# Rescheduling the softmax, probability-transpose and spectrum-product steps across the Scalar and Vector streams of each channel chunk

A Trainium2 kernel in raw Bass, reviewed for correctness before it was run.

## The reference

~~~python
import math
import numpy as np
import jax
import jax.numpy as jnp
from jax import lax
D_MODEL = 2048
BATCH = 1
SEQ = 256
DEPTH = 1
N_META = 16
GRID_W = 64
C_HY = 1024
HY_ORDER = 2
HY_EMB = 33
HY_HID = 64
SHORT_K = 3
C_FN = 1024
FN_GROUPS = 4
C_NA = 1024
NA_HEADS = 16
NA_HEAD_DIM = C_NA // NA_HEADS
NA_KH_MAX = 8
NA_KW = 16
NA_QB = 16
NA_KU = 32
N_BRANCH = 3
EPS = 1e-6
NEG_INF = -1e30
SPLIT_SIZES = ((HY_ORDER + 1) * C_HY, C_HY, C_FN, C_FN, 3 * C_NA, C_NA, N_BRANCH * D_MODEL)
N_IN = sum(SPLIT_SIZES)
kernel_name = 'hybrid_hyena_fnet_natten_encoder'
def rmsnorm(x, g):
    xf = x.astype(jnp.float32)
    y = xf * lax.rsqrt(jnp.mean(xf * xf, axis=-1, keepdims=True) + EPS)
    return (y * g.astype(jnp.float32)).astype(x.dtype)
def short_conv(x, w, b):
    L = x.shape[1]
    p = SHORT_K // 2
    xp = jnp.pad(x, ((0, 0), (p, p), (0, 0)))
    y = xp[:, 0:L] * w[0]
    for j in range(1, SHORT_K):
        y = y + xp[:, j:j + L] * w[j]
    return y + b
def hyena_filters(L, w1, b1, w2, b2, w3, b3, w4, freq, decay):
    f32 = jnp.float32
    t = jnp.linspace(0.0, 1.0, L, dtype=f32)[:, None]
    bands = (HY_EMB - 1) // 2
    w = 2.0 * math.pi * jnp.arange(L, dtype=f32)[:, None] / L
    f = jnp.linspace(1e-4, bands - 1, bands, dtype=f32)[None, :]
    z = jnp.concatenate([t, jnp.cos(f * w), -jnp.sin(f * w)], axis=-1)
    fr = freq.astype(f32)
    h = jnp.sin(fr * (z @ w1.astype(f32) + b1.astype(f32)))
    h = jnp.sin(fr * (h @ w2.astype(f32) + b2.astype(f32)))
    h = jnp.sin(fr * (h @ w3.astype(f32) + b3.astype(f32)))
    h = (h @ w4.astype(f32)).reshape(L, HY_ORDER, 2, C_HY)
    h = h * jnp.exp(-t[:, :, None, None] * jnp.abs(decay.astype(f32)))
    hf = h[:, :, 0]
    hb = h[:, :, 1]
    k = jnp.concatenate([hf, jnp.zeros((1, HY_ORDER, C_HY), f32), hb[1:][::-1]], axis=0)
    return jnp.fft.rfft(k, axis=0)
def fftconv(v, kf, skip):
    L = v.shape[1]
    vf = jnp.fft.rfft(v.astype(jnp.float32), n=2 * L, axis=1)
    y = jnp.fft.irfft(vf * kf[None], n=2 * L, axis=1)[:, :L]
    return y + v.astype(jnp.float32) * skip.astype(jnp.float32)
def hyena_mixer(u, x1, x2, kf, skip):
    z = fftconv(u, kf[:, 0], skip[0])
    z = x1.astype(jnp.float32) * z
    z = fftconv(z, kf[:, 1], skip[1])
    z = x2.astype(jnp.float32) * z
    return z.astype(u.dtype)
def fourier_mixer(xb):
    B, L, C = xb.shape
    xg = xb.astype(jnp.float32).reshape(B, L, FN_GROUPS, C // FN_GROUPS)
    y = jnp.fft.fft2(xg, axes=(1, 3), norm='ortho').real
    return y.reshape(B, L, C).astype(xb.dtype)
def na_tables(rows):
    kh = min(NA_KH_MAX, rows)
    rs = np.clip(np.arange(rows) - kh // 2, 0, rows - kh)
    cs = np.clip(np.arange(GRID_W) - NA_KW // 2, 0, GRID_W - NA_KW)
    ncb = GRID_W // NA_QB
    cu = np.clip(np.arange(ncb) * NA_QB - NA_KW // 2, 0, GRID_W - NA_KU)
    col_idx = cu[:, None] + np.arange(NA_KU)[None, :]
    qcol = np.arange(ncb)[:, None] * NA_QB + np.arange(NA_QB)[None, :]
    kcol = col_idx[:, None, :]
    qcs = cs[qcol][:, :, None]
    mask = (kcol >= qcs) & (kcol < qcs + NA_KW)
    dc_idx = np.clip(kcol - qcol[:, :, None] + NA_KW - 1, 0, 2 * NA_KW - 2)
    return kh, rs, col_idx, mask, dc_idx
def neighborhood_attention(q, k, v, rpb, meta_bias):
    B, Lt, _ = q.shape
    n = Lt - N_META
    rows = n // GRID_W
    kh, rs, col_idx, mask, dc_idx = na_tables(rows)
    H, dh = NA_HEADS, NA_HEAD_DIM
    scale = dh ** -0.5
    f32 = jnp.float32
    def heads(t):
        return t.reshape(B, Lt, H, dh).transpose(0, 2, 1, 3)
    qh, kh_, vh = heads(q), heads(k), heads(v)
    q_m, k_m, v_m = qh[:, :, :N_META], kh_[:, :, :N_META], vh[:, :, :N_META]
    def grid(t):
        return t[:, :, N_META:].reshape(B, H, rows, GRID_W, dh)
    q_g, k_g, v_g = grid(qh), grid(kh_), grid(vh)
    mb = meta_bias.astype(f32)
    rpb32 = rpb.astype(f32)
    s_m = jnp.einsum('bhqd,bhmd->bhqm', q_m, k_m).astype(f32) * scale + mb[None, :, None, :]
    o_m = jnp.einsum('bhqm,bhmd->bhqd', jax.nn.softmax(s_m, axis=-1).astype(v.dtype), v_m)
    ncb = GRID_W // NA_QB
    def row(args):
        q_r, r, r0 = args
        kb = lax.dynamic_slice_in_dim(k_g, r0, kh, axis=2)[:, :, :, col_idx]
        vb = lax.dynamic_slice_in_dim(v_g, r0, kh, axis=2)[:, :, :, col_idx]
        qb = q_r.reshape(B, H, ncb, NA_QB, dh)
        s_g = jnp.einsum('bhnqd,bhrnkd->bhnqrk', qb, kb).astype(f32) * scale
        dr = r0 + jnp.arange(kh, dtype=jnp.int32) - r + (NA_KH_MAX - 1)
        bias = jnp.take(rpb32, dr, axis=1)[:, :, dc_idx]
        s_g = s_g + bias.transpose(0, 2, 3, 1, 4)[None]
        s_g = jnp.where(mask[:, :, None, :], s_g, NEG_INF)
        s_x = jnp.einsum('bhnqd,bhmd->bhnqm', qb, k_m).astype(f32) * scale + mb[None, :, None, None, :]
        s = jnp.concatenate([s_g.reshape(B, H, ncb, NA_QB, kh * NA_KU), s_x], axis=-1)
        p = jax.nn.softmax(s, axis=-1).astype(v.dtype)
        p_g = p[..., :kh * NA_KU].reshape(B, H, ncb, NA_QB, kh, NA_KU)
        p_x = p[..., kh * NA_KU:]
        o = jnp.einsum('bhnqrk,bhrnkd->bhnqd', p_g, vb) + jnp.einsum('bhnqm,bhmd->bhnqd', p_x, v_m)
        return o.reshape(B, H, GRID_W, dh)
    o_rows = lax.map(row, (jnp.moveaxis(q_g, 2, 0), jnp.arange(rows, dtype=jnp.int32),
                           jnp.asarray(rs, dtype=jnp.int32)))
    o_g = jnp.moveaxis(o_rows, 0, 2).reshape(B, H, n, dh)
    o = jnp.concatenate([o_m, o_g], axis=2)
    return o.transpose(0, 2, 1, 3).reshape(B, Lt, C_NA)
def mixer_layer(h, norm_g, w_in, conv_w, conv_b, w1, b1, w2, b2, w3, b3, w4, freq, decay, skip,
                rpb, meta_bias, w_a, w_b, w_c, w_out):
    L = h.shape[1]
    xn = rmsnorm(h, norm_g)
    z = xn @ w_in
    idx = [int(i) for i in np.cumsum(SPLIT_SIZES)[:-1]]
    hy_in, hy_gate, fn_in, fn_gate, qkv, na_gate, merge = jnp.split(z, idx, axis=-1)
    hy_in = short_conv(hy_in, conv_w, conv_b)
    u, x1, x2 = jnp.split(hy_in, HY_ORDER + 1, axis=-1)
    kf = hyena_filters(L, w1, b1, w2, b2, w3, b3, w4, freq, decay)
    y_a = hyena_mixer(u, x1, x2, kf, skip) * jax.nn.silu(hy_gate)
    y_b = fourier_mixer(fn_in) * jax.nn.silu(fn_gate)
    q, k, v = jnp.split(qkv, 3, axis=-1)
    y_c = neighborhood_attention(q, k, v, rpb, meta_bias) * jax.nn.silu(na_gate)
    g_a, g_b, g_c = jnp.split(jax.nn.sigmoid(merge), N_BRANCH, axis=-1)
    m = g_a * (y_a @ w_a) + g_b * (y_b @ w_b) + g_c * (y_c @ w_c)
    return h + m @ w_out
def setup_inputs(seed: int = 0) -> dict:
    key = jax.random.key(seed)
    ks = jax.random.split(key, 24)
    def nrm(k, shape, std):
        return std * jax.random.normal(k, shape, jnp.float32)
    L = SEQ + N_META
    decay0 = jnp.linspace(math.log(1e-2) / 1.5, math.log(1e-2) / 0.3, C_HY, dtype=jnp.float32)
    return {
        'x': nrm(ks[0], (BATCH, SEQ, D_MODEL), 1.0),
        'meta_tokens': nrm(ks[1], (N_META, D_MODEL), 1.0),
        'norm_g': 1.0 + nrm(ks[2], (DEPTH, D_MODEL), 0.02),
        'w_in': nrm(ks[3], (DEPTH, D_MODEL, N_IN), D_MODEL ** -0.5),
        'hy_conv_w': nrm(ks[4], (DEPTH, SHORT_K, (HY_ORDER + 1) * C_HY), SHORT_K ** -0.5),
        'hy_conv_b': nrm(ks[5], (DEPTH, (HY_ORDER + 1) * C_HY), 0.02),
        'hy_flt_w1': nrm(ks[6], (DEPTH, HY_EMB, HY_HID), HY_EMB ** -0.5),
        'hy_flt_b1': nrm(ks[7], (DEPTH, HY_HID), 0.1),
        'hy_flt_w2': nrm(ks[8], (DEPTH, HY_HID, HY_HID), HY_HID ** -0.5),
        'hy_flt_b2': nrm(ks[9], (DEPTH, HY_HID), 0.1),
        'hy_flt_w3': nrm(ks[10], (DEPTH, HY_HID, HY_HID), HY_HID ** -0.5),
        'hy_flt_b3': nrm(ks[11], (DEPTH, HY_HID), 0.1),
        'hy_flt_w4': nrm(ks[12], (DEPTH, HY_HID, HY_ORDER * 2 * C_HY), 0.5 * L ** -0.5),
        'hy_flt_freq': 1.0 + nrm(ks[13], (DEPTH, HY_HID), 0.1),
        'hy_decay': jnp.broadcast_to(decay0, (DEPTH, HY_ORDER, 2, C_HY)) + nrm(ks[14], (DEPTH, HY_ORDER, 2, C_HY), 0.1),
        'hy_skip': nrm(ks[15], (DEPTH, HY_ORDER, C_HY), 0.5),
        'na_rpb': nrm(ks[16], (DEPTH, NA_HEADS, 2 * NA_KH_MAX - 1, 2 * NA_KW - 1), 0.1),
        'na_meta_bias': nrm(ks[17], (DEPTH, NA_HEADS, N_META), 0.1),
        'w_branch_a': nrm(ks[18], (DEPTH, C_HY, D_MODEL), C_HY ** -0.5),
        'w_branch_b': nrm(ks[19], (DEPTH, C_FN, D_MODEL), C_FN ** -0.5),
        'w_branch_c': nrm(ks[20], (DEPTH, C_NA, D_MODEL), C_NA ** -0.5),
        'w_out': nrm(ks[21], (DEPTH, D_MODEL, D_MODEL), D_MODEL ** -0.5),
        'final_g': 1.0 + nrm(ks[22], (D_MODEL,), 0.02),
    }
def reference(x, meta_tokens, norm_g, w_in, hy_conv_w, hy_conv_b, hy_flt_w1, hy_flt_b1, hy_flt_w2,
              hy_flt_b2, hy_flt_w3, hy_flt_b3, hy_flt_w4, hy_flt_freq, hy_decay, hy_skip, na_rpb,
              na_meta_bias, w_branch_a, w_branch_b, w_branch_c, w_out, final_g):
    B = x.shape[0]
    meta = jnp.broadcast_to(meta_tokens[None].astype(x.dtype), (B, N_META, D_MODEL))
    h = jnp.concatenate([meta, x], axis=1)
    for i in range(DEPTH):
        h = mixer_layer(h, norm_g[i], w_in[i], hy_conv_w[i], hy_conv_b[i],
                        hy_flt_w1[i], hy_flt_b1[i], hy_flt_w2[i], hy_flt_b2[i], hy_flt_w3[i], hy_flt_b3[i],
                        hy_flt_w4[i], hy_flt_freq[i], hy_decay[i], hy_skip[i],
                        na_rpb[i], na_meta_bias[i], w_branch_a[i], w_branch_b[i], w_branch_c[i], w_out[i])
    return rmsnorm(h, final_g)[:, N_META:]
_drawn_inputs = setup_inputs
def setup_inputs(seed=0):
    import zlib
    import numpy as np
    out = dict(_drawn_inputs(seed))
    spreads = {}
    factors = {'norm_g': 4.802,
     'hy_conv_b': 3.776,
     'na_rpb': 50.936,
     'na_meta_bias': 173.157,
     'final_g': 22.656}
    for name, (base, spread) in spreads.items():
        noise = np.random.default_rng([zlib.crc32(name.encode()), seed]).standard_normal(out[name].shape)
        drawn = base * np.exp(spread * noise) if base else spread * noise
        out[name] = jnp.asarray(drawn.astype(out[name].dtype))
    for name, factor in factors.items():
        out[name] = (out[name] * factor).astype(out[name].dtype)
    return out
~~~

## The kernel before

This version passed the check below.

Parts that the change does not touch are left out, as marked.

~~~python
from contextlib import ExitStack
import math
import numpy as np
import concourse.bass as bass
from concourse import mybir
F32 = mybir.dt.float32
F32R = mybir.dt.float32r
ALU = mybir.AluOpType
ACT = mybir.ActivationFunctionType
D = 2048
L = 272
NM = 16
NG = L - NM
C = 1024
CC = 256
CH = C // CC
KT = D // 128
EPS = 1e-6
GRID_W = 64
KW = 16
HEADS = 16
HC = HEADS // CH
RPB_R, RPB_C = 15, 31
HID, EMB = 64, 33
FFT_N = 2 * L
HL = L // 2
TOK = [(NM, 128), (NM + 128, 128), (0, NM)]
BLOCKS = [("u", 0, L), ("q", 6 * C, NG), ("k", 7 * C, L), ("v", 8 * C, L), ("x1", C, L), ("x2", 2 * C, NG + 2),
          ("hgate", 3 * C, NG), ("fin", 4 * C, L), ("ngate", 9 * C, NG), ("fgate", 5 * C, NG)]
NBLK = len(BLOCKS)
S1 = 2 * NBLK
EARLY = 4
W2 = CH * S1
WB = 2 * CC
JW = D // WB
S2 = 18
W3 = W2 + JW * S2
NW = W3 + 4 * JW
FK = CC // 2 + 1
STACK = 64 + NM
BRANCHES = (1, 0, 2)
PLACE = (2, 0, 1)
NG_F = 2 * CH
TWO_PI = 2.0 * math.pi
MAGIC = 1.5 * 2.0 ** 23
BT = NM + 6 * GRID_W + NM
RPB_W = 5 * RPB_C + GRID_W
CLAMP = 3.1415925
BLOCK_AT = {name: i for i, (name, _, _) in enumerate(BLOCKS)}
LAST = CH - 1
# ... lines 51 to 61 left out
FPOS = np.concatenate([np.arange(256, L), np.arange(0, 256, 2), np.arange(1, 256, 2)])
FSTACK = 4 * 128 + 8 * NM
FWIDE = FSTACK + 4 * 128 + 2 * NM
# ... lines 65 to 136 left out
def build(nc, x, meta, w_stream, filt_in, sym_in, fch_in, ftok_in, net_in, negt_in, mask_in, ident_in, params_in, w4,
          decay, rpb, mbias, final_g, out):
    y_dram = nc.dram_tensor("branch_y", [3, 128, 2 * CH, NG], F32, kind="Internal").ap()
# ... lines 140 to 260 left out
    CW, CB, SK, NGC = 0, 72, 96, 112
    with ExitStack() as ctx:
        ps = ctx.enter_context(nc.psum_tensor("ps", [128, 8, 512], F32))
        def sem(name):
            return ctx.enter_context(nc.semaphore(name))
# ... lines 266 to 370 left out
        SMALL = 10
# ... lines 372 to 390 left out
        def _(pool):
# ... lines 392 to 439 left out
            pool.wait_ge(xt_mm, KT)
            nc.gpsimd.memset(y_hi[0:STACK, 2, :, :].rearrange("p r n -> p (r n)").bitcast(F32), 0.0).then_inc(zeroed, 1)
            load_filter(1)
            pool.wait_ge(kx_mm, 1)
# ... lines 444 to 448 left out
            for c in range(LAST):
# ... lines 450 to 452 left out
                pool.wait_ge(w4hi_done, 2 * c + 3)
                nc.gpsimd.tensor_tensor(w4_lo[:, :, :], w4s[:, :, :], w4_hi[:, :, :].bitcast(F32), ALU.subtract).then_inc(w4lo_done, 1)
                store_y(c, 0, ya_done)
                store_y(c, 2, yc_done)
# ... lines 457 to 478 left out
        PAIR, FORMER = pair_of()
        @block.tensor
        def _(pe):
# ... lines 482 to 506 left out
            def make_h4(g, tt):
                p, n = TOK[tt]
                bank = 6 + (tt == 1)
                if tt == 0:
                    pe.wait_ge(w4lo_done, g + 1)
                    if g:
                        pe.wait_ge(k_done, g)
                if tt == 1 and g:
                    pe.wait_ge(kf_evac, g)
                    if g % 2 == 0:
                        pe.wait_ge(o_done, g // 2 * HC)
# ... lines 518 to 582 left out
            def forward(f, bank):
                fp, fn = TOK[f]
                for ri in range(2):
# ... lines 586 to 589 left out
                    last = stacked(out_ap, sym_hi[0:STACK, rest:rest + fn], uT_hi[0:STACK, 2, :], False, True)
                last.then_inc(fwd_mm, 1)
            def forward_extra():
                for ri in range(2):
# ... lines 594 to 597 left out
                    last = stacked(wide_ap, sym_hi[0:STACK, rest:rest + 3 * NM], uT_hi[0:STACK, 2, :], False, True)
                last.then_inc(fwd_mm, 1)
            def inverse():
                for i in range(2):
# ... lines 602 to 618 left out
            def turn_p():
                for a in range(2):
# ... lines 621 to 625 left out
                    last = nc.tensor.transpose(ps[0:NM, 7, 128 * a:128 * a + 128], sco[:, a, m0:m0 + NM], ident[:, :])
                last.then_inc(pt_mm, 1)
            def attend(hh):
                out_ap = ps[:, 7, NG:2 * NG]
# ... lines 630 to 633 left out
                mm(out_ap, second, pT_hi[:, 1, :], start=False, stop=False)
                mm(out_ap, second, pT_lo[:, 1, :], start=False, stop=True).then_inc(pv_mm, 1)
            def fnet_channels(t, bank):
                p, n = TOK[t]
# ... lines 638 to 689 left out
            for c in range(CH):
                for t in range(S1):
# ... lines 692 to 728 left out
                    if t == 5:
                        pe.wait_ge(y_full, c * 6 + 1)
                        forward_extra()
                    if t == 7:
                        pe.wait_ge(proj_read, blocks_read(c, "k"))
                        pe.wait_ge(k_done, 2 * c + 2)
                        pe.wait_ge(kf_evac, 2 * c + 2)
                        scores(0)
                    if t == 8:
                        pe.wait_ge(p_done, c * HC + 1)
                        turn_p()
                        pe.wait_ge(proj_read, blocks_read(c, "v"))
                        pe.wait_ge(y_full, c * 6 + 3)
                        turn(v, 4)
                    if t == 9:
                        pe.wait_ge(pt_lo, c * HC + 1)
                        scores(1)
                        pe.wait_ge(t_lo, c * 3 + 2)
                        pe.wait_ge(ylo_done, c * 6 + 3)
                        inverse()
                    if t in (10, 12, 14):
                        hh = (t - 8) // 2
                        pe.wait_ge(pt_lo, c * HC + hh)
                        pe.wait_ge(smax_done, c * HC + hh + 1)
                        attend(hh - 1)
# ... lines 754 to 766 left out
                    if t == 13:
                        pe.wait_ge(y_full, c * 6 + 4)
                        forward_extra()
                    if t == 15:
                        pe.wait_ge(ylo_done, c * 6 + 6)
                        inverse()
                        pe.wait_ge(o_done, c * HC + 3)
# ... lines 774 to 859 left out
        def _(act):
            A = nc.scalar.activation
# ... lines 862 to 925 left out
            def keep_x(g):
                c, o_ = divmod(g, 2)
                act.wait_ge(kx_mm, g + 1)
                if c:
                    act.wait_ge(y_full, 6 * c - 3 + 3 * o_)
                A(kspec[:, o_, 0, :, :].rearrange("p r n -> p (r n)"), ps[:, 7, :], ACT.Copy).then_inc(kx_evac, 1)
            def keep_f(g):
                act.wait_ge(kf_mm, g + 1)
                if g > 1:
                    act.wait_ge(y_full, 6 * (g // 2) - 3 + 3 * (g % 2))
                A(kspec[0:NM, g % 2, 2, :, :].rearrange("p r n -> p (r n)"), ps[2 * NM:3 * NM, 7, :],
                  ACT.Copy).then_inc(kf_half, 1)
# ... lines 938 to 980 left out
            def evac(c, name, b):
# ... lines 982 to 1017 left out
                ins.then_inc(a_ev, 1)
            def turned(n_th, done, dst, rest, bank, ready, w=CC, twin=32):
                act.wait_ge(ready, n_th)
                A(dst, ps[:, bank, :].rearrange("p (t n) -> p t n", t=2), ACT.Copy)
                A(rest[0:NM], ps[0:NM, bank + 1, 0:w], ACT.Copy)
                A(rest[twin:twin + NM], ps[0:NM, bank + 1, 0:w], ACT.Copy).then_inc(done, 1)
            def turned_values(c):
                act.wait_ge(t_mm, c * 3 + 2)
                A(v_two[:, :, 0:64], ps[:, 4, :].rearrange("p (b n) -> p b n", n=64), ACT.Copy)
                A(vT_rest[0:NM], ps[0:NM, 5, 0:CC], ACT.Copy)
                A(vT_rest[32:32 + NM], ps[0:NM, 5, 0:CC], ACT.Copy).then_inc(t_hi, 1)
            def attended(c, hh):
                r = slice(64 * (hh % 2), 64 * (hh % 2) + 64)
                low = slice(64 - 64 * (hh % 2), 128 - 64 * (hh % 2))
                act.wait_ge(pv_mm, c * HC + hh + 1)
                if hh < HC - 1:
                    act.wait_ge(pt_mm, c * HC + hh + 2)
                if c and hh < 2:
                    act.wait_ge(yc_done, c)
                A(o[r, hh // 2, :].rearrange("p (r n) -> p r n", r=4),
                  ps[low, 7, NG:2 * NG].rearrange("p (r n) -> p r n", r=4)[:, :, ::-1], ACT.Copy).then_inc(o_half, 1)
            def spectra(c, fs, order):
                for f in fs:
                    n = TOK[f][1]
                    if f == 2:
                        act.wait_ge(fwd_mm, c * 6 + (3 * order + 3))
                        A(extra[0:NM, :, :].rearrange("p r n -> p (r n)"), ps[2 * NM:3 * NM, 4, :], ACT.Copy).then_inc(fx_half, 1)
                    act.wait_ge(y_full, c * 6 + (3 * order + f + 1))
                    ins = A(y_hi[0:n, f, :, :], prod[0:n, 2, :, :], ACT.Copy)
                    if f == 2:
                        ins = A(y_hi[32:32 + n, f, :, :], prod[0:n, 2, :, :], ACT.Copy)
                    ins.then_inc(yhi_done, 1)
            def soft(c, hh):
                act.wait_ge(smax_done, c * HC + hh + 1)
                for a in range(2):
                    ins = A(sco[:, a, :], sco[:, a, :], ACT.Exp, bias=stat[:, 2 + a:3 + a], accum_out=stat[:, 4 + a:5 + a])
                ins.then_inc(exp_done, 1)
            def split_branch(b):
                act.wait_ge(y_landed[b], 16)
                A(yb_hi[:, b, :, :].rearrange("p k n -> p (k n)"), y_raw[:, PLACE[b], :], ACT.Copy).then_inc(bhi_done, 1)
            def gated(j, b):
                m = 3 * j + b
                act.wait_ge(half_used, 2 * (W2 + S2 * j + 6 * b + 4))
                if m == 1:
                    act.wait_ge(y_written, 48 * CH)
                if m >= 2:
                    act.wait_ge(br_read, m - 1)
                pair = PAIR["gate", j, b]
                A(mgate[:, m % 2, :, :], ps[:, pair:pair + 2, :], ACT.Sigmoid).then_inc(gate_done, 1)
            def channels_high(f, second):
                if not second:
                    for r in range(2):
# ... lines 1070 to 1082 left out
                filter_step(-1, 16 + p, 2)
                if p == 1:
                    evac(-1, "fin", 7)
                if p == 3:
                    act.wait_ge(zeroed, 5)
                    channels_high(0, False)
                    evac(-1, "fgate", 9)
            for c in range(0, CH):
                for t in range(S1):
                    filter_step(c, t, 0)
                    split(slab_of(c, t) + 2, 0)
                    filter_step(c, t, 1)
                    split(slab_of(c, t) + 2, 1)
                    filter_step(c, t, 2)
                    if t in (3, 11):
                        turned(c * 3 + (1 if t == 3 else 3), t_hi, uT_hi[:, 0:2, :], uT_hi[:, 2, :], 4, t_mm)
                    if t % 2 and BLOCKS[t // 2][0] != "v" and (c < LAST or t not in (15, 19)):
                        evac(c, BLOCKS[t // 2][0], t // 2)
                    if t == 4:
                        spectra(c, (0, 1), 0)
                    if t == 5:
                        keep_f(2 * c + 1)
                    if t == 6:
                        spectra(c, (2,), 0)
                    if t in (10, 12, 14):
                        attended(c, (t - 10) // 2)
                    if t == 15:
                        attended(c, 3)
                    if t in (8, 10, 12, 14):
                        turned(c * HC + (t - 6) // 2, pt_hi, pT_hi[:, :, :], pT_rest, 6, pt_mm, NG, 64)
                    if t == 8:
                        turned_values(c)
                    if t in (7, 9, 11, 13):
                        soft(c, (t - 7) // 2)
                    if t == 12:
                        spectra(c, (0, 1), 1)
                    if t == 13:
                        spectra(c, (2,), 1)
                    if t == 0 and c == 0:
                        channels_high(0, True)
                    if t in (16, 17) and c < LAST:
                        channels_high(c + 1, t == 17)
                    if c == LAST and t == 18:
                        split_branch(0)
                    if c == LAST and t == 19:
                        gated(0, 0)
            def merged_high(j):
                act.wait_ge(mt_mm, j + 1)
                pair = PAIR["turn", j]
                A(m_hi[:, 4 * j:4 * j + 4, :].rearrange("p k n -> p (k n)"),
                  ps[:, pair:pair + 2, :].rearrange("p a n -> p (a n)"), ACT.Copy).then_inc(mhi_done, 1)
            for j in range(JW):
                for t in range(0 if j else 4, S2):
                    if j == 0 and t in (5, 7):
                        split_branch((t - 3) // 2)
                    split_both(W2 + S2 * j + t + 2)
                    if j and t == 2:
# ... lines 1140 to 1165 left out
        def _(dve):
            V = nc.vector
            def lo_part(dst, src, hi):
                return V.tensor_tensor(dst, src, hi.bitcast(F32), ALU.subtract)
            def split(w, part):
# ... lines 1171 to 1176 left out
            class turn:
                n = 0
            def link(ins):
                turn.n += 1
                ins.then_inc(dve_link, 1)
                dve.wait_ge(dve_link, turn.n)
            def mlp_layer(layer):
# ... lines 1184 to 1194 left out
                V.tensor_scalar(red[:, 0, :], red[:, 1, :], CLAMP, -CLAMP, ALU.min, ALU.max).then_inc(mlp_red, 1)
            def deviation(t, nth):
                n = TOK[t][1]
                dve.wait_ge(x_std, nth)
                V.reciprocal(stat[0:n, 12 + t:13 + t], stat[0:n, 8 + t:9 + t]).then_inc(x_rstd, 1)
                dve.wait_ge(x_rstd, nth)
            def turned_low(ks):
                for k in ks:
                    dve.wait_ge(xt_hi, k + 1)
                    V.scalar_tensor_tensor(xn_lo[:, k, :], ps[:, 4 + k % 4, 0:L], params[:, NGC + k:NGC + k + 1],
                                           xn_hi[:, k, :].bitcast(F32), ALU.mult, ALU.subtract).then_inc(xt_lo, 1)
            def weights4_low(g):
                dve.wait_ge(w4hi_done, g + 1)
                lo_part(w4_lo[:, :, :], w4s[:, :, :], w4_hi[:, :, :]).then_inc(w4lo_done, 1)
            V.memset(stat[:, 11:12], EPS).then_inc(eps_set, 1)
            dve.wait_ge(first_landed, 16)
            mlp_layer(0)
            deviation(2, 1)
            mlp_layer(1)
            V.tensor_scalar(xin[0:NM, 2, :], xin[0:NM, 2, :], stat[0:NM, 14:15], None, ALU.mult).then_inc(meta_scaled, 1)
            deviation(0, 2)
            V.tensor_scalar(xin[:, 0, :], xin[:, 0, :], stat[:, 12:13], None, ALU.mult).then_inc(x_scaled, 1)
            deviation(1, 3)
            for cols in (slice(0, D // 2), slice(D // 2, D)):
                V.tensor_scalar(xin[:, 1, cols], xin[:, 1, cols], stat[:, 13:14], None, ALU.mult).then_inc(x1_scaled, 1)
            dve.wait_ge(small_landed, 32)
            turned_low(range(2))
# ... lines 1222 to 1229 left out
            dve.wait_ge(hid_hi, 1)
            lo_part(hid_s[HID:2 * HID, :], hid[:, :], hid_s[0:HID, :]).then_inc(hid_done, 1)
            turned_low(range(12, KT))
            def sum_and_difference(g, tt):
# ... lines 1234 to 1239 left out
                V.tensor_tensor(hm[0:n, :, :].rearrange("p d n -> p (d n)"), ps[0:n, 6 + (tt == 1), :],
                                env.rearrange("p d n -> p (d n)"), ALU.mult).then_inc(h4_read, 1)
                dve.wait_ge(h4_read, m + 1)
                if m:
                    dve.wait_ge(sdlo_done, m)
                V.tensor_tensor(sd[0:n, 0, :], hm[0:n, 0, :], hm[0:n, 1, :], ALU.add)
                V.tensor_tensor(sd[0:n, 1, :], hm[0:n, 0, :], hm[0:n, 1, :], ALU.subtract).then_inc(sd_done, 1)
            def sd_low(g, tt):
                n, m = TOK[tt][1], 3 * g + tt
                dve.wait_ge(sdhi_done, m + 1)
                if tt < 2:
                    lo_part(sd_lo[:, tt, :, :], sd[:, :, :], sd_hi[:, tt, :, :]).then_inc(sdlo_done, 1)
                else:
                    lo_part(sd_rest[64:64 + n, :, :], sd[0:n, :, :], sd_rest[0:n, :, :]).then_inc(sdlo_done, 1)
            def sum_f(g):
                dve.wait_ge(kf_half, g + 1)
                rows = kspec[0:NM, g % 2, 2, :, :].rearrange("p r n -> p (r n)")
                V.tensor_tensor(rows, rows, ps[0:NM, 7, :], ALU.add).then_inc(kf_evac, 1)
            def both_bins(g):
                o_ = g % 2
# ... lines 1260 to 1263 left out
                link(V.tensor_tensor(mirrored, even, odd, ALU.subtract))
                V.tensor_tensor(even, even, odd, ALU.add).then_inc(k_done, 1)
            split(1, 1)
            def filter_step(c, t, place_):
# ... lines 1268 to 1302 left out
            def fold_fin(c, b):
# ... lines 1304 to 1311 left out
                V.tensor_tensor(fi[:, :, NM + 128:L], src[:, :, 1:129], fi[:, :, NM + 128:L], ALU.subtract)
                V.tensor_tensor(fi[:, :, 7:14], src[:, :, 129:136], fi[:, :, 7:14], ALU.subtract).then_inc(fi_done, 1)
            def fin_low(c):
                dve.wait_ge(fihi_done, c + 2)
                lo_part(fi_lo[:, :, :], fi[:, :, :], fi_hi[:, :, :]).then_inc(proj_read, 1)
            def evac(c, name, b):
                bank = bank_of(c, b)
# ... lines 1319 to 1325 left out
                if name in ("u", "x1", "x2"):
# ... lines 1327 to 1333 left out
                    tap(0, 0, slice(p0 + 1, L), slice(0, L - p0 - 1))
                    link(tap(0, 1, slice(p0 + 1, L), slice(0, L - p0 - 1)))
                    tap(2, 0, slice(p0, L - 1), slice(1, L - p0))
                    ins = tap(2, 1, slice(p0, L - 1), slice(1, L - p0))
                elif name == "q":
                    for hh in range(HC):
                        r, other = (slice(64 * ((hh + n) % 2), 64 * ((hh + n) % 2) + 64) for n in range(2))
                        ins = V.scalar_tensor_tensor(q_two[other, hh, :].rearrange("p (r n) -> p r n", r=4),
                                                     ps[r, bank + hh // 2, 0:NG].rearrange("p (r n) -> p r n", r=4)[:, :, ::-1], 0.125,
                                                     q_two[r, hh, :].rearrange("p (r n) -> p r n", r=4).bitcast(F32),
                                                     ALU.mult, ALU.subtract)
                elif name == "k":
                    dve.wait_ge(h4_read, 6 * c + 6)
                    for odd in range(2):
                        r = slice(64 * odd, 64 * odd + 64)
                        for rows in (0, 64):
                            ins = lo_part(k_lo[rows:rows + 64, odd:HC:2, 0:L], ps[r, bank:bank + 2, 0:L],
                                          k_hi[r, odd:HC:2, 0:L])
                    link(ins)
                    ins = V.tensor_copy(k_lo[:, :, L:L + NM], k_lo[:, :, 0:NM].bitcast(F32))
                else:
                    ins = V.scalar_tensor_tensor(gate[:, :, :], gate[:, :, :], 1.0, src16, ALU.add, ALU.mult)
                ins.then_inc(proj_read, 1)
            def turned(n_th, hi_ready, done, dst, hi, rest, bank, w=CC, row=64):
                dve.wait_ge(hi_ready, n_th)
                lo_part(dst, ps[:, bank, :].rearrange("p (t n) -> p t n", t=2), hi)
                lo_part(rest[row:row + NM], ps[0:NM, bank + 1, 0:w], rest[0:NM]).then_inc(done, 1)
            def spectra(c, fs, order):
                for f in fs:
                    n = TOK[f][1]
                    nth = 3 * order + f + 1
                    if f == 0:
                        dve.wait_ge(k_done, 2 * c + order + 1)
                    if f == 2:
                        dve.wait_ge(kf_evac, 2 * c + order + 1)
                    dve.wait_ge(fwd_mm, c * 6 + nth)
                    bank = ps[0:n, 4 + f % 2, :].rearrange("p (r n) -> p r n", r=2)
                    if f == 2:
                        dve.wait_ge(fx_half, c * 2 + order + 1)
                        link(V.tensor_tensor(extra[0:NM, :, :], extra[0:NM, :, :], bank, ALU.add))
                        bank = extra[0:NM, :, :]
                    V.tensor_tensor(prod[0:n, 0, :, :], bank, kspec[0:n, order, f, :, :], ALU.mult)
                    link(V.tensor_tensor(prod[0:n, 1, :, :], bank, kspec[0:n, order, f, ::-1, :], ALU.mult))
                    V.tensor_tensor(prod[0:n, 2, 0, :], prod[0:n, 0, 0, :], prod[0:n, 0, 1, :], ALU.subtract)
                    V.tensor_tensor(prod[0:n, 2, 1, :], prod[0:n, 1, 0, :], prod[0:n, 1, 1, :], ALU.add).then_inc(y_full, 1)
                    if f == 2 and order == 0:
                        biased(c, 0)
                    dve.wait_ge(yhi_done, c * 6 + nth)
                    lo_part(y_lo[0:n, f, :, :] if f < 2 else y_hi[64:64 + n, f, :, :], prod[0:n, 2, :, :],
                            y_hi[0:n, f, :, :]).then_inc(ylo_done, 1)
            def fold(src):
                mirror = src[:, :, ::-1]
                V.tensor_tensor(folded[:, :, NM:NM + 128], src[:, :, 0:128], mirror[:, :, 0:128], ALU.add)
                V.tensor_tensor(folded[:, :, NM + 128:L], src[:, :, 0:128], mirror[:, :, 0:128], ALU.subtract)
                V.tensor_tensor(folded[:, :, 0:NM // 2], src[:, :, 128:HL], mirror[:, :, 128:HL], ALU.add)
                V.tensor_tensor(folded[:, :, NM // 2:NM], src[:, :, 128:HL], mirror[:, :, 128:HL],
                                ALU.subtract).then_inc(fold_done, 1)
            def unfold(c, src, skip, p0):
                for i in range(2):
                    by = params[:, c * 2 + skip + i:c * 2 + skip + i + 1]
                    V.scalar_tensor_tensor(u[:, i, p0:HL], src[:, i, p0:HL], by, ps[:, 4 + i, p0:HL], ALU.mult, ALU.add)
                    ins = V.scalar_tensor_tensor(u[:, i, HL:L][:, ::-1], src[:, i, HL:L][:, ::-1], by, ps[:, 4 + i, 0:HL],
                                                 ALU.mult, ALU.add)
                link(ins)
                V.tensor_tensor(u[:, :, p0:HL], u[:, :, p0:HL], ps[:, 4:6, HL + p0:L], ALU.add)
                V.tensor_tensor(u[:, :, HL:L][:, :, ::-1], u[:, :, HL:L][:, :, ::-1], ps[:, 4:6, HL:L],
                                ALU.subtract).then_inc(unfolded, 1)
                dve.wait_ge(unfolded, 2 * c + (2 if p0 else 1))
            def biased(c, hh):
                if hh == 0:
                    dve.wait_ge(b_ready, c + 1)
                dve.wait_ge(s_mm, c * HC + hh + 1)
                V.memset(stat[:, 11:12], 0.0)
                for a in range(2):
                    b0 = NM + 2 * GRID_W if a == 0 else 0
                    ins = V.tensor_tensor_reduce(sco[:, a, :], ps[:, 6 + a, 0:L], bias_t[:, hh, b0:b0 + L], 1.0, -3.0e38,
                                                 ALU.add, ALU.max, stat[:, 6 + a:7 + a])
                link(ins)
                V.tensor_scalar(stat[:, 2:4], stat[:, 6:8], -1.0, None, ALU.mult).then_inc(smax_done, 1)
            def normalized(c, hh):
                dve.wait_ge(exp_done, c * HC + hh + 1)
                link(V.reciprocal(stat[:, 8:10], stat[:, 4:6]))
# ... lines 1416 to 1418 left out
            def turned_values(c):
                dve.wait_ge(t_hi, c * 3 + 2)
                lo_part(v_two[:, :, 64:128], ps[:, 4, :].rearrange("p (b n) -> p b n", n=64), v_two[:, :, 0:64])
                lo_part(vT_rest[64:64 + NM], ps[0:NM, 5, 0:CC], vT_rest[0:NM]).then_inc(t_lo, 1)
            def attended(c, hh):
                r = slice(64 * (hh % 2), 64 * (hh % 2) + 64)
                dve.wait_ge(o_half, c * HC + hh + 1)
                rows = o[r, hh // 2, :].rearrange("p (r n) -> p r n", r=4)
                V.tensor_tensor(rows, rows, ps[r, 7, NG:2 * NG].rearrange("p (r n) -> p r n", r=4)[:, :, ::-1],
                                ALU.add).then_inc(o_done, 1)
            def channels_low(f, second):
                if not second:
                    for r in range(2):
                        dve.wait_ge(n1_hi, f * 3 + r + 1)
                        half = slice(FK * r, FK * r + FK)
                        lo_part(p2_lo[:, r, half], ps[:, 4 + r, half], p2_hi[:, r, half]).then_inc(n1_lo, 1)
                else:
                    dve.wait_ge(n1_hi, f * 3 + 3)
                    lo_part(p2_hi[64:64 + NM, 2, :], ps[0:NM, 4, 0:2 * FK], p2_hi[0:NM, 2, :]).then_inc(n1_lo, 1)
            def fourier_gated(f, gate_read):
                dve.wait_ge(n2_mm, f + 1)
                if f:
                    dve.wait_ge(y_written, f * 48)
                dve.wait_ge(proj_read, gate_read)
                V.scalar_tensor_tensor(ystage[:, :, :], ps[:, 4, :].rearrange("p (i n) -> p i n", i=2), 0.5,
                                       gate[:, :, :], ALU.mult, ALU.mult).then_inc(yb_done, 1)
            def split_branch(b):
                dve.wait_ge(bhi_done, b + 1)
                lo_part(yb_lo[:, b, :, :].rearrange("p k n -> p (k n)"), y_raw[:, PLACE[b], :],
                        yb_hi[:, b, :, :].rearrange("p k n -> p (k n)")).then_inc(blo_done, 1)
            for p in range(EARLY):
                filter_step(-1, 16 + p, 0)
                split(p + 2, 0)
                filter_step(-1, 16 + p, 1)
                split(p + 2, 1)
                filter_step(-1, 16 + p, 2)
                if p == 1:
                    fold_fin(-1, 7)
                    fin_low(-1)
                if p == 3:
                    dve.wait_ge(zeroed, 5)
                    channels_low(0, False)
                    evac(-1, "fgate", 9)
            for c in range(0, CH):
                for t in range(S1):
                    filter_step(c, t, 0)
                    if t in (9, 11, 13):
                        biased(c, (t - 7) // 2)
                    split(slab_of(c, t) + 2, 0)
                    filter_step(c, t, 1)
                    if t == 7:
                        normalized(c, 0)
                        evac(c, "v", 3)
                    split(slab_of(c, t) + 2, 1)
                    if t == 2:
                        dve.wait_ge(proj_read, blocks_read(c, "u"))
                        if c:
                            dve.wait_ge(t_mm, c * 3)
                        fold(u)
                    filter_step(c, t, 2)
                    if t in (9, 11, 13):
                        normalized(c, (t - 7) // 2)
                    if t in (3, 11):
                        turned(c * 3 + (1 if t == 3 else 3), t_hi, t_lo, uT_lo[:, :, :], uT_hi[:, 0:2, :], uT_hi[:, 2, :], 4)
                    if t == 15 and c < LAST:
                        fold_fin(c, 7)
                    elif t % 2 and t != 7 and (c < LAST or t not in (15, 19)):
                        evac(c, BLOCKS[t // 2][0], t // 2)
                    if t == 0 and c == 0:
                        channels_low(0, True)
                    if t == 1 and c == 0:
                        fourier_gated(0, 2)
                    if t == 4:
                        spectra(c, (0, 1), 0)
                    if t == 5:
                        sum_f(2 * c + 1)
                    if t == 6:
                        spectra(c, (2,), 0)
                    if t in (8, 10, 12, 14):
                        turned(c * HC + (t - 6) // 2, pt_hi, pt_lo, pT_lo[:, :, :], pT_hi[:, :, :], pT_rest, 6, NG, 32)
                    if t in (10, 12, 14):
                        attended(c, (t - 10) // 2)
                    if t == 8:
                        turned_values(c)
                    if t == 9:
                        dve.wait_ge(inv_mm, c * 2 + 1)
                        unfold(c, u, SK, 0)
                        link(V.tensor_tensor(x1[:, :, :], x1[:, :, :], u[:, :, :], ALU.mult))
                        dve.wait_ge(t_mm, c * 3 + 1)
                        fold(x1)
                    if t == 12:
                        spectra(c, (0, 1), 1)
                    if t == 13:
                        spectra(c, (2,), 1)
                    if t == 15:
                        dve.wait_ge(inv_mm, c * 2 + 2)
                        unfold(c, x1, SK + 8, NM)
                        if c < LAST:
                            fin_low(c)
                        attended(c, 3)
                        link(V.tensor_tensor(u[:, :, NM:L], u[:, :, NM:L], x2[:, :, NM:L], ALU.mult))
                        dve.wait_ge(y_written, c * 48 + 16)
                        V.scalar_tensor_tensor(ystage[:, :, :], u[:, :, NM:L], 0.5, gate[:, :, :], ALU.mult, ALU.mult).then_inc(ya_done, 1)
                    if t in (16, 17) and c < LAST:
                        channels_low(c + 1, t == 17)
                    if t == 17:
                        dve.wait_ge(y_written, c * 48 + 32)
                        dve.wait_ge(proj_read, blocks_read(c, "ngate"))
                        V.scalar_tensor_tensor(ystage[:, :, :], o[:, :, :], 0.5, gate[:, :, :], ALU.mult, ALU.mult).then_inc(yc_done, 1)
                    if t == 19 and c < LAST:
                        fourier_gated(c + 1, blocks_read(c, "fgate"))
                    if t == 18 and c == LAST:
                        split_branch(0)
                    if t == 19 and c == LAST:
                        dve.wait_ge(inv_mm, 2 * CH)
                        dve.wait_ge(yc_done, CH)
                        dve.wait_ge(s_mm, HC * CH)
                        V.tensor_copy(xg_hi[:, :, :], xn_hi[:, :, NM:L].bitcast(F32)).then_inc(xg_done, 1)
            def merged_low(j):
                dve.wait_ge(mhi_done, j + 1)
                pair = PAIR["turn", j]
                lo_part(m_lo[:, 4 * j:4 * j + 4, :].rearrange("p k n -> p (k n)"),
                        ps[:, pair:pair + 2, :].rearrange("p a n -> p (a n)"),
                        m_hi[:, 4 * j:4 * j + 4, :].rearrange("p k n -> p (k n)")).then_inc(mlo_done, 1)
            def weighted(j, b):
# ... lines 1544 to 1547 left out
                if b == 0:
                    if j:
                        dve.wait_ge(mt_mm, j)
                    else:
                        dve.wait_ge(y_written, 48 * CH)
                    V.tensor_tensor(msum[:, :, :], mgate[:, m % 2, :, :], ps[:, pair:pair + 2, :], ALU.mult).then_inc(br_read, 1)
                else:
                    V.tensor_tensor(mterm[:, :, :], mgate[:, m % 2, :, :], ps[:, pair:pair + 2, :], ALU.mult).then_inc(br_read, 1)
                    dve.wait_ge(br_read, m + 1)
                    ins = V.tensor_tensor(msum[:, :, :], msum[:, :, :], mterm[:, :, :], ALU.add)
# ... lines 1558 to 1574 left out
            def add_block(i, tt):
# ... lines 1576 to 1580 left out
                else:
                    dve.wait_ge(half_used, 2 * (W3 + 4 * i + 4))
                V.tensor_tensor(h[:, tt, cols], h[:, tt, cols], ps[:, PAIR["out", i] + tt, :], ALU.add).then_inc(h_sum, 1)
                dve.wait_ge(h_sum, 2 * i + tt + 1)
                V.tensor_tensor(hg[:, tt, cols], h[:, tt, cols], fg[:, cols], ALU.mult).then_inc(hg_done, 1)
            for i in range(JW):
                for t in range(4):
# ... lines 1588 to 1595 left out
            def reciprocal_deviation(tt):
                dve.wait_ge(f_sq, 2 * JW - 1 + tt)
                link(V.tensor_reduce(stat[:, tt:tt + 1], fsq[:, tt, :], mybir.AxisListType.X, ALU.add))
                V.tensor_scalar(stat[:, 4 + tt:5 + tt], stat[:, tt:tt + 1], 1.0 / D, EPS, ALU.mult, ALU.add).then_inc(f_var, 1)
                dve.wait_ge(f_std, tt + 1)
                V.reciprocal(stat[:, 6 + tt:7 + tt], stat[:, 8 + tt:9 + tt]).then_inc(f_rstd, 1)
                dve.wait_ge(f_rstd, tt + 1)
            reciprocal_deviation(0)
            dve.wait_ge(hg_done, 2 * JW - 1)
            V.tensor_scalar(hg[:, 0, :], hg[:, 0, :], stat[:, 6:7], None, ALU.mult).then_inc(f_done, 1)
            add_block(JW - 1, 1)
            reciprocal_deviation(1)
            dve.wait_ge(hg_done, 2 * JW)
            V.tensor_scalar(hg[:, 1, 0:D // 2], hg[:, 1, 0:D // 2], stat[:, 7:8], None, ALU.mult).then_inc(f_done, 1)
def slab_stream(w_in, wa, wb, wc, wo):
    def slab(w, k0, c0):
# ... lines 1612 to 1641 left out
def kernel(x, meta_tokens, norm_g, w_in, hy_conv_w, hy_conv_b, hy_flt_w1, hy_flt_b1, hy_flt_w2, hy_flt_b2, hy_flt_w3,
# ... lines 1643 to 1672 left out
    args = {n: nc.dram_tensor(n, a.shape, mybir.dt.from_np(a.dtype), kind="ExternalInput").ap() for n, a in arrays.items()}
    out = nc.dram_tensor("out", [NG, D], F32, kind="ExternalOutput").ap()
# ... lines 1675 to 1678 left out
~~~

## The change

The change fills idle time on the Scalar and Vector engines in the chunk loop. The Vector `spectra` routine is split into `straight`, `crossed` and `spectrum_low`, so the first product of block 1 runs while the Scalar engine rounds block 0. Head 0's exponential and normalisation move up to t = 6, and head 3's biased maximum moves up to t = 12. Head 2's output and head 3's transposed probabilities are evacuated at t = 13, inside the last spectrum step. The arithmetic and the semaphore totals are meant to stay the same.

~~~diff
--- before.py
+++ after.py
@@ -1041,8 +1041,11 @@
                     n = TOK[f][1]
                     if f == 2:
                         act.wait_ge(fwd_mm, c * 6 + (3 * order + 3))
                         A(extra[0:NM, :, :].rearrange("p r n -> p (r n)"), ps[2 * NM:3 * NM, 4, :], ACT.Copy).then_inc(fx_half, 1)
+                    if f == 2 and order == 1:
+                        attended(c, 2)
+                        turned(c * HC + 4, pt_hi, pT_hi[:, :, :], pT_rest, 6, pt_mm, NG, 64)
                     act.wait_ge(y_full, c * 6 + (3 * order + f + 1))
                     ins = A(y_hi[0:n, f, :, :], prod[0:n, 2, :, :], ACT.Copy)
                     if f == 2:
                         ins = A(y_hi[32:32 + n, f, :, :], prod[0:n, 2, :, :], ACT.Copy)
@@ -1103,17 +1106,18 @@
                     if t == 5:
                         keep_f(2 * c + 1)
                     if t == 6:
                         spectra(c, (2,), 0)
-                    if t in (10, 12, 14):
+                        soft(c, 0)
+                    if t in (10, 12):
                         attended(c, (t - 10) // 2)
                     if t == 15:
                         attended(c, 3)
-                    if t in (8, 10, 12, 14):
+                    if t in (8, 10, 12):
                         turned(c * HC + (t - 6) // 2, pt_hi, pT_hi[:, :, :], pT_rest, 6, pt_mm, NG, 64)
                     if t == 8:
                         turned_values(c)
-                    if t in (7, 9, 11, 13):
+                    if t in (9, 11, 13):
                         soft(c, (t - 7) // 2)
                     if t == 12:
                         spectra(c, (0, 1), 1)
                     if t == 13:
@@ -1357,31 +1361,32 @@
             def turned(n_th, hi_ready, done, dst, hi, rest, bank, w=CC, row=64):
                 dve.wait_ge(hi_ready, n_th)
                 lo_part(dst, ps[:, bank, :].rearrange("p (t n) -> p t n", t=2), hi)
                 lo_part(rest[row:row + NM], ps[0:NM, bank + 1, 0:w], rest[0:NM]).then_inc(done, 1)
-            def spectra(c, fs, order):
-                for f in fs:
-                    n = TOK[f][1]
-                    nth = 3 * order + f + 1
-                    if f == 0:
-                        dve.wait_ge(k_done, 2 * c + order + 1)
-                    if f == 2:
-                        dve.wait_ge(kf_evac, 2 * c + order + 1)
-                    dve.wait_ge(fwd_mm, c * 6 + nth)
-                    bank = ps[0:n, 4 + f % 2, :].rearrange("p (r n) -> p r n", r=2)
-                    if f == 2:
-                        dve.wait_ge(fx_half, c * 2 + order + 1)
-                        link(V.tensor_tensor(extra[0:NM, :, :], extra[0:NM, :, :], bank, ALU.add))
-                        bank = extra[0:NM, :, :]
-                    V.tensor_tensor(prod[0:n, 0, :, :], bank, kspec[0:n, order, f, :, :], ALU.mult)
-                    link(V.tensor_tensor(prod[0:n, 1, :, :], bank, kspec[0:n, order, f, ::-1, :], ALU.mult))
-                    V.tensor_tensor(prod[0:n, 2, 0, :], prod[0:n, 0, 0, :], prod[0:n, 0, 1, :], ALU.subtract)
-                    V.tensor_tensor(prod[0:n, 2, 1, :], prod[0:n, 1, 0, :], prod[0:n, 1, 1, :], ALU.add).then_inc(y_full, 1)
-                    if f == 2 and order == 0:
-                        biased(c, 0)
-                    dve.wait_ge(yhi_done, c * 6 + nth)
-                    lo_part(y_lo[0:n, f, :, :] if f < 2 else y_hi[64:64 + n, f, :, :], prod[0:n, 2, :, :],
-                            y_hi[0:n, f, :, :]).then_inc(ylo_done, 1)
+            def straight(c, f, order):
+                n = TOK[f][1]
+                if f == 0:
+                    dve.wait_ge(k_done, 2 * c + order + 1)
+                if f == 2:
+                    dve.wait_ge(kf_evac, 2 * c + order + 1)
+                dve.wait_ge(fwd_mm, c * 6 + (3 * order + f + 1))
+                bank = ps[0:n, 4 + f % 2, :].rearrange("p (r n) -> p r n", r=2)
+                if f == 2:
+                    dve.wait_ge(fx_half, c * 2 + order + 1)
+                    link(V.tensor_tensor(extra[0:NM, :, :], extra[0:NM, :, :], bank, ALU.add))
+                    bank = extra[0:NM, :, :]
+                V.tensor_tensor(prod[0:n, 0, :, :], bank, kspec[0:n, order, f, :, :], ALU.mult)
+                return bank
+            def crossed(f, order, bank):
+                n = TOK[f][1]
+                link(V.tensor_tensor(prod[0:n, 1, :, :], bank, kspec[0:n, order, f, ::-1, :], ALU.mult))
+                V.tensor_tensor(prod[0:n, 2, 0, :], prod[0:n, 0, 0, :], prod[0:n, 0, 1, :], ALU.subtract)
+                V.tensor_tensor(prod[0:n, 2, 1, :], prod[0:n, 1, 0, :], prod[0:n, 1, 1, :], ALU.add).then_inc(y_full, 1)
+            def spectrum_low(c, f, order):
+                n = TOK[f][1]
+                dve.wait_ge(yhi_done, c * 6 + (3 * order + f + 1))
+                lo_part(y_lo[0:n, f, :, :] if f < 2 else y_hi[64:64 + n, f, :, :], prod[0:n, 2, :, :],
+                        y_hi[0:n, f, :, :]).then_inc(ylo_done, 1)
             def fold(src):
                 mirror = src[:, :, ::-1]
                 V.tensor_tensor(folded[:, :, NM:NM + 128], src[:, :, 0:128], mirror[:, :, 0:128], ALU.add)
                 V.tensor_tensor(folded[:, :, NM + 128:L], src[:, :, 0:128], mirror[:, :, 0:128], ALU.subtract)
@@ -1461,14 +1466,13 @@
                     evac(-1, "fgate", 9)
             for c in range(0, CH):
                 for t in range(S1):
                     filter_step(c, t, 0)
-                    if t in (9, 11, 13):
+                    if t in (9, 11):
                         biased(c, (t - 7) // 2)
                     split(slab_of(c, t) + 2, 0)
                     filter_step(c, t, 1)
                     if t == 7:
-                        normalized(c, 0)
                         evac(c, "v", 3)
                     split(slab_of(c, t) + 2, 1)
                     if t == 2:
                         dve.wait_ge(proj_read, blocks_read(c, "u"))
@@ -1487,17 +1491,18 @@
                     if t == 0 and c == 0:
                         channels_low(0, True)
                     if t == 1 and c == 0:
                         fourier_gated(0, 2)
-                    if t == 4:
-                        spectra(c, (0, 1), 0)
                     if t == 5:
                         sum_f(2 * c + 1)
                     if t == 6:
-                        spectra(c, (2,), 0)
-                    if t in (8, 10, 12, 14):
+                        crossed(2, 0, straight(c, 2, 0))
+                        biased(c, 0)
+                        spectrum_low(c, 2, 0)
+                        normalized(c, 0)
+                    if t in (8, 10, 12):
                         turned(c * HC + (t - 6) // 2, pt_hi, pt_lo, pT_lo[:, :, :], pT_hi[:, :, :], pT_rest, 6, NG, 32)
-                    if t in (10, 12, 14):
+                    if t in (10, 12):
                         attended(c, (t - 10) // 2)
                     if t == 8:
                         turned_values(c)
                     if t == 9:
@@ -1505,12 +1510,22 @@
                         unfold(c, u, SK, 0)
                         link(V.tensor_tensor(x1[:, :, :], x1[:, :, :], u[:, :, :], ALU.mult))
                         dve.wait_ge(t_mm, c * 3 + 1)
                         fold(x1)
-                    if t == 12:
-                        spectra(c, (0, 1), 1)
+                    if t in (4, 12):
+                        order = t // 12
+                        crossed(0, order, straight(c, 0, order))
+                        bank = straight(c, 1, order)
+                        spectrum_low(c, 0, order)
+                        crossed(1, order, bank)
+                        if t == 12:
+                            biased(c, 3)
+                        spectrum_low(c, 1, order)
                     if t == 13:
-                        spectra(c, (2,), 1)
+                        crossed(2, 1, straight(c, 2, 1))
+                        turned(c * HC + 4, pt_hi, pt_lo, pT_lo[:, :, :], pT_hi[:, :, :], pT_rest, 6, NG, 32)
+                        attended(c, 2)
+                        spectrum_low(c, 2, 1)
                     if t == 15:
                         dve.wait_ge(inv_mm, c * 2 + 2)
                         unfold(c, x1, SK + 8, NM)
                         if c < LAST:
~~~

## The check

The check is the build for the chip, then a run in the instruction-level simulator with its race detector on. The run must end, and the outputs must be finite and agree with the reference within bounds. The ways it can end:

A. it passes
B. a data race: two accesses to the same memory (SBUF, PSUM or DRAM) that nothing orders, a PSUM bank conflict among them
C. a semaphore race: a wait that different increments can meet, or an increment or clear that is not ordered with a wait and can change what the wait sees
D. deadlock or hang: instructions wait on each other for ever, whether the build finds the cycle, the simulator stops, or the run times out
E. NaN or inf turns up in an output or on the way
F. wrong values: finite, but they differ from the reference by more than the check allows
G. a read of memory that was never written or still holds another tile's data, or an access out of bounds
H. the build refuses the kernel: no space, an operand or instruction that the hardware rules do not allow, or a check of the builder such as low-precision accumulation
I. the chip stops the program with an error

## The review, before the run

Deadlock comes first, because several waits move one trip earlier.

**t = 6.** Vector runs `crossed(2, 0, straight(c, 2, 0))`, `biased(c, 0)`, `spectrum_low`, `normalized(c, 0)`.
- `biased` waits for `scores(0)` at PE trip 7, as it already did. That needs slab 7, split at trip 5, plus `k_done` and `kf_evac`.
- - Scalar finishes `spectra(c, (2,), 0)`, which needs `fwd_mm` c\*6+3 and `y_full` c\*6+3, before `soft(c, 0)` waits for `smax_done`.
- `normalized(c, 0)` then gets `exp_done` c\*4+1. PE needs `p_done` only at trip 8. No cycle.

**t = 12.** `biased(c, 3)` needs `s_mm` c\*4+4.
- The site of `scores(3)` is not shown. By the pattern of trip 9 it is PE trip 13, after `pt_lo` c\*4+3 and probably `o_done` c\*4+2.
- Both increments come from `turned` and `attended(c, 1)`, which stand before the spectrum block in Vector's trip 12.
- Slab 13 was split at trip 11.
- `forward_extra` at trip 13 needs `y_full` c\*6+4, which `crossed(0, …)` has already given.
- The visible PE waits on `ylo_done` are for c\*6+3 and c\*6+6, so delaying value c\*6+5 blocks nothing.

**t = 13.** Scalar runs `soft(c, 3)`, the `extra` copy, `attended(c, 2)`, `turned(c * HC + 4, …)`, then the wait for `y_full` c\*6+6.
- `attended` needs `pv_mm` c\*4+3 and `pt_mm` c\*4+4, from PE trip 14.
- That trip needs `smax_done` c\*4+4 (Vector trip 12), `p_done` c\*4+4 (Vector's `normalized(c, 3)`, before its t == 13 block) and slab 14 (split at trip 12).
- Vector gives `y_full` before its own `turned`, so Scalar and Vector do not wait on each other.
- PE trip 15 needs `ylo_done` c\*6+6 and `o_done` c\*4+3. Both now come from Vector trip 13.

**Counts.** `smax_done`, `exp_done`, `p_done`, `pt_hi`, `pt_lo`, `o_half` and `o_done` still rise four times per chunk, in head order. `y_full`, `yhi_done` and `ylo_done` still rise six times. The (14−6)//2 of the old call equals the literal 4.

**PSUM.**
- Banks 6 and 7: `attend(2)` waits for `smax_done` c\*4+4, so it cannot write bank 7 while `biased(c, 3)` reads it.
- Scalar reads bank 7 only after `pt_mm`. Vector reads banks 6 and 7 after `pt_hi` and `o_half`.
- Bank 4 is rewritten by `forward_extra` only after `y_full`. `straight(c, 1, order)` reads bank 5, which the inverse rewrites only after the later `ylo_done`.

**SBUF.**
- `sco`: `scores(3)` follows `turn_p` of head 2 in PE order, so `s_mm` orders the overwrite.
- `stat`: columns 2:4 and 6:8 are rewritten after `normalized(c, 2)` has seen `exp_done`.
- `pT_hi` and `pT_lo`: `attend(2)` finishes before `pt_mm` c\*4+4.
- `prod[:, 2]`: `crossed(1, …)` comes after `spectrum_low(c, 0, order)`, which waits for `yhi_done`. Its linked multiply also retires that low-part read.

**Least trust: `prod[:, 0]`.** `straight(c, 1, order)` overwrites it two Vector instructions after `prod[0:n, 2, 0, :]` read it. The only wait between is on `fwd_mm`, which says nothing about Vector.

The old loop passed through `yhi_done` first. The code elsewhere protects what looks like the same hazard, with `link` in `both_bins`.

It is write-after-read on one in-order engine, with another instruction between. The same-engine hazard that the Trainium skill's VectorE page measures is read-after-write. If that order keeps the write behind the subtract's read, both values are read as meant, the new one only after the `link` in `crossed`, so the numbers are right. The remaining risk is a detector that demands a semaphore here too.

**Numerics, shapes and dtypes.** Operands and formulas are unchanged. `t // 12` gives order 0 at t = 4 and order 1 at t = 12.

Chances: A 64%, B 23%, C 1%, D 7%, E 1%, F 2%, G 1%, H 1%, I 0%.

Forecast: A

## The result

The version failed with a data race.

~~~text
RaceCondition: Single-core race (core 0)
WRITE(prod_106) without proper synchronization with prior op READ(prod_106) which is DVE instruction #129, but this WRITE is only synchronized with DVE instructions through #128.
Prior Instruction I-10465 : DVE TensorTensor wait:S[dve_link]>=25 out=[dt.float32@prod_106_set+1024:[[1536, 128], [1, 256]]] in=[dt.float32@prod_106_set:[[1536, 128], [1, 256]], dt.float32@prod_106_set+256:[[1536, 128], [1, 256]]] op=AluOpType.subtract 
Current Instruction I-10468 : DVE TensorTensor wait:S[fwd_mm]>=2 out=[dt.float32@prod_106_set:[[1536, 128], [1, 512]]] in=[dt.float32@ps_set+2560:[[4096, 128], [1, 512]], dt.float32@kspec_73_set+512:[[3072, 128], [1, 512]]] op=AluOpType.mult 
~~~

## The repair

A later version passed the same check. Against the failing version:

~~~diff
--- before.py
+++ after.py
@@ -1368,18 +1368,20 @@
                     dve.wait_ge(k_done, 2 * c + order + 1)
                 if f == 2:
                     dve.wait_ge(kf_evac, 2 * c + order + 1)
                 dve.wait_ge(fwd_mm, c * 6 + (3 * order + f + 1))
                 bank = ps[0:n, 4 + f % 2, :].rearrange("p (r n) -> p r n", r=2)
                 if f == 2:
                     dve.wait_ge(fx_half, c * 2 + order + 1)
                     link(V.tensor_tensor(extra[0:NM, :, :], extra[0:NM, :, :], bank, ALU.add))
                     bank = extra[0:NM, :, :]
+                if f == 1:
+                    dve.wait_ge(y_full, c * 6 + (3 * order + 1))
                 V.tensor_tensor(prod[0:n, 0, :, :], bank, kspec[0:n, order, f, :, :], ALU.mult)
                 return bank
             def crossed(f, order, bank):
                 n = TOK[f][1]
                 link(V.tensor_tensor(prod[0:n, 1, :, :], bank, kspec[0:n, order, f, ::-1, :], ALU.mult))
                 V.tensor_tensor(prod[0:n, 2, 0, :], prod[0:n, 0, 0, :], prod[0:n, 0, 1, :], ALU.subtract)
                 V.tensor_tensor(prod[0:n, 2, 1, :], prod[0:n, 1, 0, :], prod[0:n, 1, 1, :], ALU.add).then_inc(y_full, 1)
             def spectrum_low(c, f, order):
                 n = TOK[f][1]
~~~

## Why

**Where it fails.** The two operands in the message identify the lines.
- The earlier instruction reads `prod_106` at offsets 0 and 256 and writes offset 1024. Its operator is subtract. That is `V.tensor_tensor(prod[0:n, 2, 0, :], prod[0:n, 0, 0, :], prod[0:n, 0, 1, :], ALU.subtract)` in `crossed`.
- The later instruction writes `prod_106` at offset 0 for 512 elements, which is all of `prod[:, 0]`. It reads `ps` at 2560 = 5·512, so bank 5, which is `4 + f % 2` for f = 1. It reads `kspec` at 512, which is order 0, block 1.
- Its wait is `fwd_mm` >= 2, and c\*6 + (3\*order + f + 1) = 2 with f = 1 gives c = 0, order 0. This is `straight(c, 1, order)` at t = 4 of the first chunk.

**Order of events on Vector at that trip.**
1. `straight(c, 0, order)` writes `prod[:, 0]`.
2. `crossed(0, …)` issues the linked multiply into `prod[:, 1]` and waits on `dve_link`.
3. It issues the subtract, which reads `prod[:, 0]`. The message shows this one carrying `dve_link` >= 25.
4. It issues the add, which increments `y_full`.
5. `straight(c, 1, order)` waits only on `fwd_mm` and overwrites `prod[:, 0]`.

The last Vector completion known at step 5 is that of the linked multiply. The subtract came after it, and no wait covers it. That fits "only synchronized with DVE instructions through #128", with the subtract as #129. This is a write-after-read race on one engine, Vector, and the detector does not take Vector's program order alone as synchronisation between these two instructions.

**Why the former version was ordered.** In the old loop block 0 passed `dve.wait_ge(yhi_done, c * 6 + nth)` before block 1's first product. Scalar gives `yhi_done` only after `act.wait_ge(y_full, …)`, and `y_full` comes from the add behind the subtract. The wait for the rounding therefore also retired the read of `prod[:, 0]`. Moving block 1's first product ahead of `spectrum_low(c, 0, order)` dropped that protection.

**The repair.** It adds `if f == 1:` and `dve.wait_ge(y_full, c * 6 + (3 * order + 1))` before the overwrite. In the printed code only `crossed` increments `y_full`, six times a chunk, and block 0's add brings it to exactly this value. The add stands earlier in Vector's own stream, so the wait cannot hang. It orders the add, and with it the subtract before it, ahead of the write. Within the model the detector checks, this is a real ordering edge, not a way round the check. The first product of block 1 still need not wait for Scalar's rounding of block 0.

The same code runs at t = 4 and t = 12 of all four chunks, so eight sites lack the edge. The message reports one, and the repair covers all of them. Blocks 0 and 2 need no such line, because each `straight` for them, apart from the first of the kernel, which has no earlier product to overwrite, follows a `spectrum_low` that waits on `yhi_done`.

**What has nothing to do with it.** The moves of `soft(c, 0)`, `normalized(c, 0)`, `biased(c, 3)`, `attended(c, 2)` and the fourth `turned` are unchanged in the version that passed.

**Not settled.** Whether the unsynchronised version would have given right values was not run to the end.

## On a chip

Nothing shown proves harm on a chip. The Trainium skill's page "VectorE: DVE Perf Modes" measures stale data for a same-engine read-after-write with no semaphore, but gives no measurement of a write overtaking an earlier instruction's read. Here an add also stands between the two, so harm looks unlikely, but it is not excluded.

## The review in hindsight

The review named the cause and chose another letter. Under "Least trust: `prod[:, 0]`" it gave the overwriting call, the read left open, and the fact that the remaining wait is on `fwd_mm`, "which says nothing about Vector". It also saw that the old loop had passed through `yhi_done` first.

What went wrong is the weight given to "It is write-after-read on one in-order engine, with another instruction between" and "so the numbers are right", neither of which the run disproves. That weighed the hazard by its effect on values. The check runs with a race detector, so the question was whether a semaphore covers the read. The review left that as a remaining risk and gave B 23%.

The printed code already pointed to it more firmly than the review allowed. In `both_bins`, `link` stands between the subtract that reads `even` and the add that overwrites it. In `sum_and_difference`, Vector runs `dve.wait_ge(sdlo_done, m)` before rewriting `sd`. The increment it waits for is attached to Vector's own `lo_part`, which reads `sd`. Two places that put a semaphore in front of a same-engine overwrite were evidence that such pairs may have to be ordered.

Nothing in the run or the repair contradicts the rest of the review. Apart from the added wait, the code that the deadlock, count and PSUM arguments concern passed unchanged in the repaired version.

## What to carry to other kernels

When an instruction moves ahead of a wait, list every hazard that wait was covering, including same-engine ones it covered only through another engine's semaphore. In hand-synchronised code under this race detector, check each buffer that Vector overwrites after an earlier Vector instruction has read it for a semaphore edge that covers the read; here program order with one instruction between was not enough. Here the detector accepted as that edge a wait on `y_full`, an increment already attached to a later Vector instruction than the read.
